# A change to a kernel

A Trainium2 kernel in Tile. Each change is traced through the code before it is run; then its result is given, and at the end why.

## The inputs

From the reference program:

~~~python
D_MODEL = 1024
BATCH = 1
SEQ = 256
DEPTH = 2
N_MEM = 256
N_Q_HEADS = 8
N_KV_HEADS = 2
HEAD_DIM = 64
Q_GROUP = N_Q_HEADS // N_KV_HEADS
WINDOW = 128
BLOCK = 128
ROT_DIM = HEAD_DIM // 4
ROPE_THETA = 500000.0
SSM_WIDTH = D_MODEL // 2
SSM_GROUP = 16
SSM_GROUPS = SSM_WIDTH // SSM_GROUP
SSM_STATE = 64
POOL_WINDOWS = (2, 4, 8, 16)
POOL_WIDTH = D_MODEL // 2
POOL_GROUP = POOL_WIDTH // len(POOL_WINDOWS)
X_HEADS = 4
X_HEAD_DIM = D_MODEL // X_HEADS
D_FF = 2816
N_EXPERTS = 8
TOP_K = 2
D_FF_EXPERT = 3584
N_BRANCHES = 3
Q_WIDTH = N_Q_HEADS * HEAD_DIM
KV_WIDTH = N_KV_HEADS * HEAD_DIM
ATTN_WIDTH = Q_WIDTH
SPLITS = (Q_WIDTH, Q_WIDTH + KV_WIDTH, Q_WIDTH + 2 * KV_WIDTH, Q_WIDTH + 2 * KV_WIDTH + SSM_WIDTH, Q_WIDTH + 2 * KV_WIDTH + SSM_WIDTH + POOL_WIDTH)
IN_WIDTH = SPLITS[-1] + N_BRANCHES * D_MODEL
DN_ALPHA = (2.0 * DEPTH) ** 0.25
DN_BETA = (8.0 * DEPTH) ** -0.25
N_DENSE = (DEPTH + 1) // 2
N_MOE = DEPTH // 2
LN_EPS = 1e-5
NEG_INF = -1e30
~~~

The reference program's inputs, by name, type and shape:

~~~text
x: float32 [1, 256, 1024]
mem: float32 [1, 256, 1024]
w_in: float32 [2, 1024, 4864]
b_gate: float32 [2, 3072]
attn_sinks: float32 [2, 8]
ssm_a_re: float32 [2, 32, 64]
ssm_a_im: float32 [2, 32, 64]
ssm_log_dt: float32 [2, 32]
ssm_b_re: float32 [2, 32, 64, 16]
ssm_b_im: float32 [2, 32, 64, 16]
ssm_c_re: float32 [2, 32, 16, 64]
ssm_c_im: float32 [2, 32, 16, 64]
ssm_d: float32 [2, 512]
ssm_w_glu: float32 [2, 512, 1024]
pool_w: float32 [2, 4, 128, 128]
pool_scale: float32 [2, 512]
w_br_attn: float32 [2, 512, 1024]
w_br_ssm: float32 [2, 512, 1024]
w_br_pool: float32 [2, 512, 1024]
w_o: float32 [2, 1024, 1024]
ln1_g: float32 [2, 1024]
ln1_b: float32 [2, 1024]
xa_wq: float32 [2, 1024, 1024]
xa_wkv: float32 [2, 1024, 2048]
xa_wo: float32 [2, 1024, 1024]
ln2_g: float32 [2, 1024]
ln2_b: float32 [2, 1024]
ffn_w_gu: float32 [1, 1024, 5632]
ffn_w_down: float32 [1, 2816, 1024]
moe_w_router: float32 [1, 1024, 8]
moe_b_router: float32 [1, 8]
moe_w_gu: float32 [1, 8, 1024, 7168]
moe_w_down: float32 [1, 8, 3584, 1024]
ln3_g: float32 [2, 1024]
ln3_b: float32 [2, 1024]
~~~

## The kernel

This version passes the check below. Parts that the changes do not touch are left out, as marked.

~~~python
import math
from contextlib import ExitStack
import numpy as np
import concourse.bass as bass
import concourse.tile as tile
from concourse import mybir
from concourse.bass import ds
from concourse._compat import with_exitstack
F32 = mybir.dt.float32
F32R = mybir.dt.float32r
I32 = mybir.dt.int32
AF = mybir.ActivationFunctionType
# ... lines 13 to 15 left out
P = 128
S = 256
D = 1024
KD = D // P
L = 2
CH = 2048
HC = 1024
# ... lines 23 to 25 left out
NT = 16
POOLW = (2, 4, 8, 16)
DFF = 2816
NFB = DFF // P
E = 8
# ... lines 31 to 52 left out
NCC = _o
# ... lines 54 to 75 left out
def _ws(w):
    k, n = w.shape
    a = w.reshape(k // P, P, n // P, P).transpose(1, 2, 0, 3).reshape(P, -1, CH)
    return a.transpose(1, 0, 2)
def _xs(w):
    k, n = w.shape
    a = w.reshape(k // P, P, n).transpose(1, 0, 2).reshape(P, -1, CH)
    return a.transpose(1, 0, 2)
def _pack_weights(d):
    out = []
    qperm = np.concatenate([np.concatenate([np.arange(HD) + HD * j, np.arange(HD) + HD * (4 + j)]) for j in range(4)])
    for l in range(L):
        w = d["w_in"][l]
        out.append(_ws(w[:, 768:1280]))
        out.append(_xs(w[:, 0:512][:, qperm]))
        out.append(_xs(w[:, 512:768]))
        out.append(_ws(w[:, 1280:1792]))
        wg = w[:, 1792:].reshape(D, 3, D)
        out.append(_ws(wg[:, 2]))
        out.append(_ws(d["w_br_pool"][l]))
        out.append(_ws(wg[:, 0]))
        out.append(_ws(wg[:, 1]))
        out.append(_ws(d["w_br_attn"][l][qperm]))
        wg = d["ssm_w_glu"][l].reshape(512, 2, 4, P).transpose(0, 2, 1, 3).reshape(512, 1024)
        out.append(_ws(wg))
# ... lines 101 to 108 stand in the diff
            out.append(_ws(wg))
            out.append(_xs(d["ffn_w_down"][0]))
    for e in range(E):
        wg = d["moe_w_gu"][0, e].reshape(KD, P, 2, NEB, 512).transpose(3, 2, 1, 0, 4)
        wg = wg.reshape(2 * NEB, P, KD, 512).reshape(2 * NEB, P, 2, CH).transpose(0, 2, 1, 3)
        out.append(wg.reshape(4 * NEB, P, CH))
        out.append(_xs(d["moe_w_down"][0, e]))
    return np.ascontiguousarray(np.concatenate(out, axis=0))
def _pack_params(d):
    r = np.zeros((L, P, NPC), np.float32)
    for l in range(L):
        def put(name, a):
            r[l, :, PC[name][0]:PC[name][1]] = a.reshape(P, -1)
        def st(a):
            return a.reshape(NT, P).T
        put("bg", d["b_gate"][l].reshape(24, P).T)
        put("psc", d["pool_scale"][l].reshape(4, P).T)
        put("dsk", d["ssm_d"][l].reshape(4, P).T)
        put("ar", st(d["ssm_a_re"][l]))
        put("ai", st(d["ssm_a_im"][l]))
        put("ldt", st(np.repeat(d["ssm_log_dt"][l][:, None], 64, axis=1)))
        put("snk", np.tile(d["attn_sinks"][l][None, :], (P, 1)))
        for nm, key, tr in (("bre", "ssm_b_re", False), ("bim", "ssm_b_im", False),
# ... lines 132 to 135 left out
            blk = np.zeros((NT, 2, 64, 2, 16), np.float32)
            a = a.reshape(NT, 2, 64, 16)
            blk[:, 0, :, 0] = a[:, 0]
            blk[:, 1, :, 1] = a[:, 1]
            put(nm, blk.reshape(NT, P, 32).transpose(1, 0, 2))
        put("pw", d["pool_w"][l].transpose(1, 0, 2))
    return r
# ... lines 143 to 162 stand in the diff
        if stop != "tap:" + name or lcur[0] != 0 or not cond:
            return
        n = int(np.prod(ap.shape[1:]))
        if ap.dtype != F32:
            ap = ap.bitcast(F32)
        dims = " ".join("abcd"[:len(ap.shape) - 1])
        if len(ap.shape) > 2:
            ap = ap.rearrange("p " + dims + " -> p (" + dims + ")")
# ... lines 171 to 177 stand in the diff
    cst = cp.tile([P, NCC], F32, name="cst")
    nc.sync.dma_start(cst, cst_in)
    def C(name):
        return cst[:, CC[name][0]:CC[name][1]]
    ident = C("id")
    def hi_of(dst, src, scale=1.0):
        A.activation(dst, src, AF.Copy, scale=scale)
    def lo_of(dst, src, hi):
        V.tensor_sub(dst, src, hi.bitcast(F32))
    pos = [0]
    def wnext(src=None):
        raw = fifo.tile([P, CH], F32, tag="raw", name="raw")
        if src is None:
            src = w_in[pos[0]]
            pos[0] += 1
        nc.sync.dma_start(raw, src)
        made = {}
        def get(c0, c1):
            h = c0 // HC
            if h not in made:
                hi = wsp.tile([P, HC], F32R, tag="whi", name="whi")
                lo = wsp.tile([P, HC], F32R, tag="wlo", name="wlo")
                r = raw[:, h * HC:(h + 1) * HC]
                hi_of(hi, r)
                lo_of(lo, r, hi)
                made[h] = (hi, lo)
            return [t[:, c0 - h * HC:c1 - h * HC] for t in made[h]]
        return get
    def mm3(ps, whi, wlo, xhi, xlo, first, last):
        T.matmul(ps, whi, xhi, start=first, stop=False)
        T.matmul(ps, whi, xlo, start=False, stop=False)
# ... lines 209 to 215 stand in the diff
        hi_of(hi, r3)
        lo_of(lo, r3, hi)
    def new_xt():
        return (xp.tile([P, KD, S], F32R, tag="xhi", name="xhi"),
                xp.tile([P, KD, S], F32R, tag="xlo", name="xlo"))
    def layer_norm(l, i, f, xt=True):
        with tc.tile_pool(name=f"ln{l}{i}", bufs=2, reuse_waits="tile") as lp:
            return layer_norm_in(l, i, f, xt, lp)
    def layer_norm_in(l, i, f, xt, lp):
        g = lp.tile([P, D], F32, name="lng", bufs=1)
        b = lp.tile([P, D], F32, name="lnb", bufs=1)
        nc.sync.dma_start(g, ln_in[l, 2 * i:2 * i + 1, :].to_broadcast([P, D]))
# ... lines 228 to 260 stand in the diff
    V.memset(halfpi, math.pi / 2)
    def ws_gemm(nob, kt, act, sink):
        per = 16 // kt
        w = None
        for ob in range(nob):
            if ob % per == 0:
                w = wnext()
            ps = psw.tile([P, 512], F32, tag="wk", name="ps")
# ... lines 269 to 272 left out
    def xs_step(accs, act, w, c0, k, nw, first, last):
        width = min(nw, 512)
        cols = [w(c0 + n * width, c0 + (n + 1) * width) for n in range(nw // width)]
        for m in range(2):
            ah = act[0][:, k, m * P:(m + 1) * P]
            al = act[1][:, k, m * P:(m + 1) * P]
            for n, (wh, wl) in enumerate(cols):
                T.matmul(accs[m][n], ah, wh, start=first, stop=False)
            for n, (wh, wl) in enumerate(cols):
                T.matmul(accs[m][n], ah, wl, start=False, stop=False)
            for n, (wh, wl) in enumerate(cols):
                T.matmul(accs[m][n], al, wh, start=False, stop=last)
    def xs_gemm(accs, act, kt, nw):
        w = None
        for k in range(kt):
            c0 = k * nw % CH
            if c0 == 0:
                w = wnext()
            xs_step(accs, act, w, c0, k, nw, k == 0, k == kt - 1)
# ... lines 292 to 303 stand in the diff
        V.scalar_tensor_tensor(r, n, -0.693359375, c, op0=ALU.mult, op1=ALU.add)
        V.scalar_tensor_tensor(r, n, 2.12194440e-4, r, op0=ALU.mult, op1=ALU.add)
        co = [1.0 / math.factorial(i) for i in range(9)]
        V.tensor_scalar(q, r, co[8], co[7], op0=ALU.mult, op1=ALU.add)
        for i in range(6, -1, -1):
            V.tensor_mul(q, q, r)
            V.tensor_scalar(q, q, co[i], None, op0=ALU.add)
# ... lines 311 to 317 stand in the diff
        return par
    def ssm_params(l, mp, par, b8, b4, b2):
        par2 = b8([P, NPC - NPK], F32, "par2")
        nc.sync.dma_start(par2, par_in[l, :, NPK:])
        def Q(name):
            if PC[name][0] < NPK:
# ... lines 324 to 338 stand in the diff
        V.scalar_tensor_tensor(rr, kk, -6.28125, th, op0=ALU.mult, op1=ALU.add)
        V.scalar_tensor_tensor(rr, kk, -0.0019350051879882812, rr, op0=ALU.mult, op1=ALU.add)
        V.scalar_tensor_tensor(rr, kk, -(TWO_PI - 6.28125 - 0.0019350051879882812), rr, op0=ALU.mult, op1=ALU.add)
        h, h2, sn, cs = t("s_h"), t("s_h2"), t("s_sn"), t("s_cs")
        V.tensor_scalar(h, rr, 0.5, None, op0=ALU.mult)
        V.tensor_mul(h2, h, h)
        sc = [(-1.0) ** i / math.factorial(2 * i + 1) for i in range(7)]
        cc = [(-1.0) ** i / math.factorial(2 * i) for i in range(8)]
        V.tensor_scalar(sn, h2, sc[6], sc[5], op0=ALU.mult, op1=ALU.add)
        for i in range(4, -1, -1):
            V.tensor_mul(sn, sn, h2)
            V.tensor_scalar(sn, sn, sc[i], None, op0=ALU.add)
        V.tensor_mul(sn, sn, h)
        V.tensor_scalar(cs, h2, cc[7], cc[6], op0=ALU.mult, op1=ALU.add)
# ... lines 353 to 355 left out
        are, aim, t1 = t("s_are"), t("s_aim"), t("s_t1")
        V.tensor_mul(aim, sn, cs)
        V.scalar_tensor_tensor(aim, aim, 2.0, r, op0=ALU.mult, op1=ALU.mult)
        V.tensor_mul(t1, sn, sn)
        V.tensor_scalar(t1, t1, -2.0, 1.0, op0=ALU.mult, op1=ALU.add)
        V.tensor_mul(are, t1, r)
        inv, num, fre, fim = t("s_inv"), t("s_num"), t("s_fre"), t("s_fim")
        V.tensor_mul(t1, Q("ar"), Q("ar"))
# ... lines 364 to 379 left out
        V.tensor_scalar(thi, tn, 65536.0, MAGIC, op0=ALU.mult, op1=ALU.add)
# ... lines 381 to 398 left out
        bt = []
        for i in range(4):
            ps = psa.tile([P, 512], F32, tag="acc", name="ps")
# ... lines 402 to 407 left out
        A.activation(nci.rearrange("p t c -> p (t c)"), Q("cim"), AF.Copy, scale=-1.0)
        cre = v3(Q("cre"))
        car = mp.tile([P, NT, 32], F32, name="car")
        nca = mp.tile([P, NT, 32], F32, name="nca")
        u = b2([P, NT, 32], "cm_u")
# ... lines 413 to 415 left out
        u = b2([P, NT, 32], "cm_u")
# ... lines 417 to 420 left out
        GP.memset(cb, 0.0)
        ps = psa.tile([P, 512], F32, tag="acc", name="ps")
        for i in range(NT):
            q, j = divmod(i, 4)
            o = ps[32 * j:32 * j + 32, 32 * q:32 * q + 32]
            T.matmul(o, bb[0][:, i, :], cre[:, i, :], start=True, stop=False, tile_position=(0, 32 * j))
            T.matmul(o, bb[1][:, i, :], nci[:, i, :], start=False, stop=True, tile_position=(0, 32 * j))
        for j in range(4):
            V.tensor_copy(cb[32 * j:32 * j + 32, :, 32 * j:32 * j + 32],
                          ps[32 * j:32 * j + 32, :P].rearrange("p (q c) -> p q c", q=4))
        bgh = mp.tile([P, 24], F32, name="bgh")
        V.tensor_scalar(bgh, Q("bg"), 0.5, None, op0=ALU.mult)
# ... lines 433 to 453 stand in the diff
            for m in range(2):
                A.copy(qkv[:, m, 0:512], accs[m][0])
                A.copy(qkv[:, m, 512:768], accs[m][1][:, :256])
                qk = qkv[:, m, 0:640].rearrange("p (h d) -> p h d", d=HD)
                t1, t2 = qk[:, :, 0:8], qk[:, :, 8:16]
                cs = C("cos")[:, m * 8:(m + 1) * 8].unsqueeze(1).to_broadcast([P, 10, 8])
                sn = C("sin")[:, m * 8:(m + 1) * 8].unsqueeze(1).to_broadcast([P, 10, 8])
                ra = wk2([P, 10, 8], "ra")
                rb = wk2([P, 10, 8], "rb")
                rc = wk2([P, 10, 8], "rc")
                V.tensor_mul(ra, t1, cs)
                V.tensor_mul(rb, t2, sn)
                V.tensor_sub(ra, ra, rb)
                V.tensor_mul(rb, t2, cs)
                V.tensor_mul(rc, t1, sn)
                V.tensor_add(t2, rb, rc)
                V.tensor_copy(t1, ra)
            up = b4([P, 4, S + 16], F32, "up")
            sa = b4([P, 4, S + 16], F32, "sa")
            sb = b4([P, 3, S + 16], F32, "sb")
            GP.memset(up[:, :, 0:16], 0.0)
            GP.memset(sa[:, :, 0:16], 0.0)
            GP.memset(sb[:, :, 0:16], 0.0)
            def up_sink(ob, ps):
                A.copy(up[:, ob, 16:], ps)
            ws_gemm(4, KD, xt, up_sink)
            V.tensor_add(sa[:, :, 16:], up[:, :, 16:], up[:, :, 15:S + 15])
            V.tensor_add(sb[:, :, 16:], sa[:, 1:4, 16:], sa[:, 1:4, 14:S + 14])
# ... lines 482 to 509 stand in the diff
            iota = C("iota")
            def ssm_half(hf):
                qs = (2 * hf, 2 * hf + 1)
                tabs = []
                for j in range(4):
                    ctab = wk.tile([P, 2, P], F32, tag="ctab", name="ctab", bufs=4)
                    stab = wk.tile([P, 2, P], F32, tag="stab", name="stab", bufs=4)
                    a = wk.tile([P, 2, P], F32, tag="ph_a", name="ph_a")
                    b = wk.tile([P, 2, P], F32, tag="ph_b", name="ph_b")
                    for tt, q in enumerate(qs):
                        GP.tensor_scalar(a[:, tt, :], iota, sp["thi"][:, 4 * q + j:4 * q + j + 1], None, op0=ALU.mult)
                    GP.tensor_scalar(b, a, MAGIC, MAGIC, op0=ALU.add, op1=ALU.subtract)
                    GP.tensor_sub(a, a, b)
                    for tt, q in enumerate(qs):
                        GP.tensor_scalar(b[:, tt, :], iota, sp["tlo"][:, 4 * q + j:4 * q + j + 1], None, op0=ALU.mult)
                    GP.tensor_add(a, a, b)
                    GP.tensor_scalar(b, a, MAGIC, MAGIC, op0=ALU.add, op1=ALU.subtract)
                    GP.tensor_sub(a, a, b)
                    A.activation(b, a, AF.Abs)
                    A.activation(stab, a, AF.Sin, scale=SIN_SCALE)
                    A.activation(ctab, b, AF.Sin, scale=-SIN_SCALE, bias=halfpi)
                    tabs.append((ctab, stab))
                    tap('ctab', ctab, hf == 0 and j == 0)
                    tap('stab', stab, hf == 0 and j == 0)
                sts = []
                for j in range(4):
                    ps = psa.tile([P, 512], F32, tag="acc", name="ps")
# ... lines 537 to 560 left out
                    sst = wk.tile([P, 2, 2, P + 1], F32, tag="sst", name="sst", bufs=4)
                    GP.memset(sst[:, :, :, 0:1], 0.0)
                    n1 = wk2([P, 2, 2, P], "sm1")
                    n2 = wk2([P, 2, 2, P], "sm2")
# ... lines 565 to 568 left out
                    sts.append(sst)
                for tt, q in enumerate(qs):
                    py = psa.tile([P, 512], F32, tag="acc", name="py")
                    T.matmul(py[:, :P], sp["cb"][:, q, :], us[:, q, 0, :], start=True, stop=False,
                             skip_group_check=True)
                    for c in range(2):
                        for par_ in range(2):
                            w = (sp["car"], sp["nca"], sp["cre"], sp["nci"])[2 * par_ + c]
# ... lines 577 to 580 left out
                    ysb = wk2([P, 2, P], "ysb")
                    V.scalar_tensor_tensor(ysb, us[:, q], Q("dsk")[:, q:q + 1],
                                           py[:, :S].rearrange("p (r j) -> p r j", r=2), op0=ALU.mult, op1=ALU.add)
                    A.activation(yg[:, q, :].rearrange("p (j r) -> p r j", r=2), ysb, AF.Gelu_apprx_tanh)
            for hf in range(2):
                ssm_half(hf)
# ... lines 587 to 593 stand in the diff
                    T.transpose(ps[:, j * P:(j + 1) * P], qkv[:, m, j * P:(j + 1) * P], ident)
                A.copy(qt[:, :, m * P:(m + 1) * P], ps.rearrange("p (j t) -> p j t", j=4))
            ps = psa.tile([P, 512], F32, tag="acc", name="ps")
# ... lines 597 to 604 stand in the diff
                nhb = 512 // kn
                pts = []
                for a in range(2):
                    s_sb = b4([P, 4, kn], F32, "att_s")
                    mx = sm.tile([P, 4], F32, tag="mx", name="mx")
                    for hb in range(4 // nhb):
                        ps = psa.tile([P, 512], F32, tag="acc", name="ps")
                        pv = ps.rearrange("p (h s) -> p h s", h=nhb)
                        for hh in range(nhb):
                            j = hb * nhb + hh
                            T.matmul(pv[:, hh, :], qt[64 * a:64 * a + 64, j, n * P:(n + 1) * P],
                                     kt_[64 * a:64 * a + 64, 0:kn], start=True, stop=True)
# ... lines 617 to 619 left out
                    snk = Q("snk")[:, 4 * a:4 * a + 4]
                    mm_ = sm.tile([P, 4], F32, tag="mm_", name="mm_")
                    nm = sm.tile([P, 4], F32, tag="nm", name="nm")
                    es_ = sm.tile([P, 4], F32, tag="es_", name="es_")
                    den = sm.tile([P, 4], F32, tag="den", name="den")
                    V.scalar_tensor_tensor(mm_, mx, 0.125, snk, op0=ALU.mult, op1=ALU.max)
                    V.tensor_scalar(nm, mm_, -1.0, None, op0=ALU.mult)
                    V.tensor_sub(es_, snk, mm_)
                    A.activation(es_, es_, AF.Exp)
# ... lines 629 to 633 left out
                    for h in range(4):
                        V.tensor_scalar(s_sb[:, h, :], s_sb[:, h, :], den[:, h:h + 1], None, op0=ALU.mult)
                    pt = b4([P, 4, n + 1, P], F32, "att_pt")
                    for hb in range(4 // nhb):
                        ps = psa.tile([P, 512], F32, tag="acc", name="ps")
                        for hh in range(nhb):
                            for b in range(n + 1):
                                c = (hh * (n + 1) + b) * P
                                T.transpose(ps[:, c:c + P], s_sb[:, hb * nhb + hh, b * P:(b + 1) * P], ident)
                        A.copy(pt[:, hb * nhb:(hb + 1) * nhb].rearrange("p h b t -> p (h b t)"), ps)
                    pts.append(pt)
                po = psa.tile([P, 512], F32, tag="acc", name="po")
                for a in range(2):
                    for j in range(4):
                        for b in range(n + 1):
                            T.matmul(po[64 * a:64 * a + 64, j * P:(j + 1) * P],
                                     qkv[:, b, 640 + 64 * a:640 + 64 * a + 64], pts[a][:, j, b, :],
                                     start=(b == 0), stop=(b == n))
                p3 = po.rearrange("p (j t) -> p j t", j=4)
                hi_of(o_hi[:, :, n * P:(n + 1) * P], p3)
                lo_of(o_lo[:, :, n * P:(n + 1) * P], p3, o_hi[:, :, n * P:(n + 1) * P])
# ... lines 655 to 660 stand in the diff
                    A.activation(gt[:, ob, :], ps, AF.Tanh, scale=0.5, bias=sp["bgh"][:, 8 * idx + ob:8 * idx + ob + 1])
                ws_gemm(8, KD, xt, sink)
                return gt
            def branch(gt, act, first):
                def sink(ob, ps):
# ... lines 666 to 672 stand in the diff
            gt = gates(2)
            mg = b8([P, 8, S], F32, "mg")
            branch(gt, (u_hi, u_lo), True)
# ... lines 676 to 697 stand in the diff
                                       op0=ALU.mult, op1=ALU.subtract)
            ws_gemm(8, 4, (y_hi, y_lo), glu_sink)
            branch(gt1, (h_hi, h_lo), False)
            tap('mg', mg)
            tap('hh', h_hi)
            g_hi = b8([P, 8, S], F32R, "g_hi")
            g_lo = b8([P, 8, S], F32R, "g_lo")
            for ob in range(8):
# ... lines 706 to 733 stand in the diff
                den = sm.tile([P, 4], F32, tag="xden", name="xden")
                for hb in range(2):
                    ps = psa.tile([P, 512], F32, tag="acc", name="ps")
                    pv = ps.rearrange("p (h s) -> p h s", h=2)
                    for hh in range(2):
                        h = 2 * hb + hh
                        for k in range(2):
                            T.matmul(pv[:, hh, :], qt[:, 2 * h + k, m * P:(m + 1) * P], kt_[:, 2 * h + k, :],
                                     start=(k == 0), stop=(k == 1))
                    V.tensor_reduce(mx[:, 2 * hb:2 * hb + 2], pv, axis=AX.X, op=ALU.max)
                    nm = sm.tile([P, 2], F32, tag="xnm", name="xnm")
                    V.tensor_scalar(nm, mx[:, 2 * hb:2 * hb + 2], -0.0625, None, op0=ALU.mult)
                    for hh in range(2):
                        h = 2 * hb + hh
                        A.activation(s_sb[:, h, :], pv[:, hh, :], AF.Exp, bias=nm[:, hh:hh + 1], scale=0.0625,
                                     accum_out=den[:, h:h + 1])
                V.reciprocal(den, den)
                for h in range(4):
                    V.tensor_scalar(s_sb[:, h, :], s_sb[:, h, :], den[:, h:h + 1], None, op0=ALU.mult)
                for b in range(2):
                    ps = psa.tile([P, 512], F32, tag="acc", name="ps")
# ... lines 755 to 762 stand in the diff
                for c in range(2):
                    for b in range(2):
                        T.matmul(pv[:, c, :], vv[:, b, (2 * h + c) * P:(2 * h + c + 1) * P], pt[:, b, h, :],
                                 start=(b == 0), stop=(b == 1))
                hs = o_hi[:, 2 * h:2 * h + 2, :]
                hi_of(hs, pv)
# ... lines 769 to 774 stand in the diff
            mp = es.enter_context(tc.tile_pool(name="ff", bufs=2, reuse_waits="tile"))
            base = pos[0]
            accs = acc4()
            hs = {}
            par = load_par(l + 1, sc)
            sp = ssm_params(l + 1, sc, par, *[lambda sh, *a, i=i: mp.tile(sh, F32, tag=f"sp{i}", name=a[-1], bufs=(1, 4, 1)[i])
                                         for i in range(3)])
            def down(i):
                w = wnext(w_in[base + NFB + i])
                act = hs.pop(i)
                for kk in range(2):
                    xs_step(accs, act, w, kk * D, kk, D, i == 0 and kk == 0, i == NFB // 2 - 1 and kk == 1)
            for hb in range(NFB):
                w = wnext(w_in[base + hb])
                ps = psw.tile([P, 512], F32, tag="wk", name="ps")
                for gu in range(2):
                    for k in range(KD):
                        c = (gu * KD + k) * P
                        mm3(ps[:, gu * S:(gu + 1) * S], *w(c, c + P), xt[0][:, k, :], xt[1][:, k, :],
                            k == 0, k == KD - 1)
                if hb % 2 == 0:
                    hh = mp.tile([P, 2, S], F32R, tag="hh", name="hh", bufs=3)
                    hl = mp.tile([P, 2, S], F32R, tag="hl", name="hl", bufs=3)
                    hs[hb // 2] = (hh, hl)
                hh, hl = hs[hb // 2]
                sl = mp.tile([P, S], F32, tag="sl", name="sl")
                A.activation(sl, ps[:, :S], AF.Silu)
                h = mp.tile([P, S], F32, tag="h", name="h")
                V.tensor_mul(h, sl, ps[:, S:])
                hi_of(hh[:, hb % 2, :], h)
                lo_of(hl[:, hb % 2, :], h, hh[:, hb % 2, :])
# ... lines 806 to 810 left out
    def moe(l, xt):
        with ExitStack() as es:
            mp = es.enter_context(tc.tile_pool(name="moe", bufs=1, reuse_waits="tile"))
            wk = es.enter_context(tc.tile_pool(name="moew", bufs=2, reuse_waits="tile"))
            psg = es.enter_context(tc.tile_pool(name="mpg", bufs=4, space=PSUM))
            psd = es.enter_context(tc.tile_pool(name="mpd", bufs=2, space=PSUM))
            pst = es.enter_context(tc.tile_pool(name="mpt", bufs=2, space=PSUM))
            wr = mp.tile([P, KD, E], F32, name="wr")
            nc.sync.dma_start(wr.rearrange("p k e -> p (k e)"), wr_in)
            br = mp.tile([P, E], F32, name="br")
# ... lines 821 to 834 left out
            sh = [P, 2, E]
            sh4 = [P, 2, E, E]
            def t(name, s=sh):
                return mp.tile(s, F32, name=name)
# ... lines 839 to 887 left out
            acc = mp.tile([P, 2, D], F32, name="macc")
            GP.memset(acc, 0.0)
            iota = C("iota")
            def prepare(slot_col):
# ... lines 892 to 900 left out
                for i, src in enumerate((xn_hi, xn_lo)):
                    for kq in range(2):
# ... lines 903 to 907 left out
                        dst = xg[i][:, 4 * kq:4 * kq + 4, :].rearrange("p k t -> p (k t)")
# ... lines 909 to 913 left out
            def gate_up(xg, src):
# ... lines 915 to 934 left out
                p3 = ps.rearrange("p (j t) -> p j t", j=4)
# ... lines 936 to 938 left out
            def down(pd, ht, nb, src):
                for c in range(2):
                    w = wnext(src(c))
                    for kk in range(2):
                        j = 2 * c + kk
                        st = nb == 0 and j == 0
# ... lines 945 to 950 left out
            def scatter(pd, pet, cw):
                y_hi = wk.tile([P, D], F32R, tag="myh", name="myh", bufs=1)
                y_lo = wk.tile([P, D], F32R, tag="myl", name="myl", bufs=1)
# ... lines 954 to 971 left out
            for e in range(E):
                xg, pet = nxt
                pd = None
                for nb in range(NEB):
# ... lines 976 to 981 left out
                    if nb == 0:
                        pd = [psd.tile([P, 512], F32, tag="dn", name="dn") for _ in range(2)]
# ... lines 984 to 992 left out
            with tc.If(n_max > P):
                with tc.For_i(0, E, 1) as i:
# ... lines 995 to 997 left out
                    s2 = wk.tile([P, 2, E], F32, tag="s2", name="s2", bufs=1)
                    c2 = wk.tile([P, 2, E], F32, tag="c2", name="c2", bufs=1)
                    se = wk.tile([P, 2], F32, tag="se", name="se", bufs=1)
                    ce = wk.tile([P, 2], F32, tag="ce", name="ce", bufs=1)
                    ohb = oh.unsqueeze(1).to_broadcast(sh)
# ... lines 1003 to 1008 left out
                    pd = [psd.tile([P, 512], F32, tag="dn", name="dn") for _ in range(2)]
                    for nb in range(NEB):
                        def src(off):
                            return lambda c: w_in[ds(base + off + c + i * NCE, 1)].rearrange("o p c -> (o p) c")
                        ht = gate_up(xg, src(4 * nb))
                        down(pd, ht, nb, src(4 * NEB + 2 * nb))
                    scatter(pd, pet, lambda m: ce[:, m:m + 1])
            layer_norm(l, 2, lambda m, n: acc[:, m, n * 512:(n + 1) * 512], xt=False)
            for m in range(2):
                nc.sync.dma_start(out[m * P:(m + 1) * P, :], x[:, m, :])
    dense = ExitStack()
# ... lines 1020 to 1026 stand in the diff
        dense.close()
    for l in range(L):
        lcur[0] = l
        if l == 0:
# ... lines 1031 to 1043 stand in the diff
            scp = tc.tile_pool(name="sc1", bufs=1, reuse_waits="tile")
            sc = scp.__enter__()
            xt, sp, par = ffn(l, xt, sc)
            if stop == "f0":
# ... lines 1048 to 1054 stand in the diff
    packed = _pack(inputs)
    nc = _bacc.Bacc("TRN2", target_bir_lowering=False, num_devices=1)
    arrays, args = {}, []
    for name in _INS:
        a = packed[name]
        arrays[f"in_{name}"] = a
        args.append(nc.dram_tensor(f"in_{name}", a.shape, mybir.dt.from_np(a.dtype), kind="ExternalInput").ap())
    args.append(nc.dram_tensor("out_0", (S, D), F32, kind="ExternalOutput").ap())
    with tile.TileContext(nc) as tc:
        tile_trunk(tc, *args)
    r = _run(nc, [arrays], core_ids=[0])
    return np.asarray(r.results[0]["out_0"]).reshape(1, S, D)
~~~

## The check

Each version is built for the chip and then run in the instruction-level simulator with its race detector on. The run must end, and the outputs must be finite and agree with the reference within bounds. A version can fail by a data race, a semaphore race, a deadlock, NaN or inf, wrong values, a read of memory that it has not written, or a refusal by the build. The simulator fills memory that was never written with NaN and refuses most reads of bytes that still belong to an earlier tile. Tile gives a tile its slot at its first write; tiles of one tag take their slots in the order in which the code first writes them, while other ready work may be reordered; a deadlock over slots is found when the kernel is built.

## Change 1, to the kernel above

~~~diff
--- before.py
+++ after.py
@@ -101,8 +101,9 @@
         out.append(_ws(d["w_br_ssm"][l]))
         out.append(_xs(d["w_o"][l]))
         out.append(_ws(d["xa_wkv"][l][:, :D]))
-        out.append(_xs(d["xa_wkv"][l][:, D:]))
         out.append(_ws(d["xa_wq"][l]))
+        out.append(_xs(d["xa_wkv"][l][:, D:D + 512]))
+        out.append(_xs(d["xa_wkv"][l][:, D + 512:]))
         out.append(_xs(d["xa_wo"][l]))
         if l == 0:
             wg = d["ffn_w_gu"][0].reshape(D, 2, NFB, P).transpose(0, 2, 1, 3).reshape(D, 2 * DFF)
@@ -143,20 +144,21 @@
 def _pack(inputs):
     d = {k: np.asarray(v) for k, v in inputs.items()}
     kt = lambda a: np.ascontiguousarray(a.reshape(S, KD, P).transpose(2, 1, 0).reshape(P, KD * S))
+    ln = np.stack([np.stack([d[f"ln{i}_{c}"][l] for i in (1, 2, 3) for c in "gb"]) for l in range(L)])
     return {
         "x": np.ascontiguousarray(d["x"][0].reshape(2, P, D).transpose(1, 0, 2).reshape(P, 2 * D)),
         "xt": kt(d["x"][0]),
         "memt": kt(d["mem"][0]),
         "w": _pack_weights(d),
         "par": _pack_params(d),
-        "ln": np.ascontiguousarray(np.stack([np.stack([d[f"ln{i}_{c}"][l] for i in (1, 2, 3) for c in "gb"])
-                                             for l in range(L)])),
+        "ln": np.ascontiguousarray(ln),
+        "lnt": np.ascontiguousarray(ln.reshape(L * 6, KD, P).transpose(2, 0, 1).reshape(P, L * 6 * KD)),
         "wr": np.ascontiguousarray(d["moe_w_router"][0].reshape(KD, P, E).transpose(1, 0, 2).reshape(P, KD * E)),
         "br": np.ascontiguousarray(np.tile(d["moe_b_router"][0][None, :], (P, 1))),
         "cst": _constants(),
     }
 @with_exitstack
-def tile_trunk(ctx, tc, x_in, xt_in, memt_in, w_in, par_in, ln_in, wr_in, br_in, cst_in, out, stop=None):
+def tile_trunk(ctx, tc, x_in, xt_in, memt_in, w_in, par_in, ln_in, lnt_in, wr_in, br_in, cst_in, out, stop=None):
     nc = tc.nc
     lcur = [0]
     def tap(name, ap, cond=True):
@@ -171,7 +173,7 @@
         nc.sync.dma_start(out.rearrange("(p r) d -> p (r d)", p=P)[:ap.shape[0], :n], ap)
     V, A, T, GP = nc.vector, nc.scalar, nc.tensor, nc.gpsimd
     cp = ctx.enter_context(tc.tile_pool(name="cp", bufs=1))
-    fifo = ctx.enter_context(tc.tile_pool(name="fifo", bufs=4))
+    fifo = ctx.enter_context(tc.tile_pool(name="fifo", bufs=3))
     wsp = ctx.enter_context(tc.tile_pool(name="wsp", bufs=3))
     xp = ctx.enter_context(tc.tile_pool(name="xp", bufs=1))
     sm = ctx.enter_context(tc.tile_pool(name="sm", bufs=2))
@@ -209,7 +211,7 @@
         T.matmul(ps, wlo, xhi, start=False, stop=last)
     x = xp.tile([P, 2, D], F32, name="x")
     nc.sync.dma_start(x.rearrange("p m d -> p (m d)"), x_in)
-    def split_dma(src, pool, hi, lo):
+    def split_dma(src, hi, lo):
         raw = fifo.tile([P, CH], F32, tag="raw", name="raw")
         nc.sync.dma_start(raw, src)
         r3 = raw.rearrange("p (k t) -> p k t", k=KD)
@@ -228,33 +230,47 @@
         nc.sync.dma_start(b, ln_in[l, 2 * i + 1:2 * i + 2, :].to_broadcast([P, D]))
         if xt:
             xhi, xlo = new_xt()
+        gt = lnt[:, l, 2 * i, :]
+        bt = lnt[:, l, 2 * i + 1, :]
+        ys = []
         for m in range(2):
             y = lp.tile([P, D], F32, tag="lny", name="lny")
+            ys.append(y)
+            st = sm.tile([P, 2, 6], F32, tag="bst", name="bst")
             for n in range(2):
                 V.scalar_tensor_tensor(y[:, n * 512:(n + 1) * 512], x[:, m, n * 512:(n + 1) * 512], ALPHA,
                                        f(m, n), op0=ALU.mult, op1=ALU.add)
-            st = sm.tile([P, 2, 6], F32, tag="bst", name="bst")
-            for n in range(2):
                 V.bn_stats(st[:, n, :], y[:, n * 512:(n + 1) * 512])
             mv = sm.tile([P, 2], F32, tag="bmv", name="bmv")
             V.bn_aggr(mv, st)
             rs = sm.tile([P, 1], F32, tag="brs", name="brs")
             ve = sm.tile([P, 1], F32, tag="bve", name="bve")
+            nb = sm.tile([P, 1], F32, tag="bnb", name="bnb")
             V.tensor_scalar(ve, mv[:, 1:2], EPS, None, op0=ALU.add)
             GP.tensor_tensor(rs, ve, mhalf, op=ALU.pow)
-            V.tensor_scalar(y, y, mv[:, 0:1], rs, op0=ALU.subtract, op1=ALU.mult)
-            V.tensor_mul(y, y, g)
-            V.tensor_add(x[:, m, :], y, b)
+            V.scalar_tensor_tensor(nb, mv[:, 0:1], -1.0, rs, op0=ALU.mult, op1=ALU.mult)
+            for n in range(2):
+                A.activation(y[:, n * 512:(n + 1) * 512], y[:, n * 512:(n + 1) * 512], AF.Identity, scale=rs, bias=nb)
             if xt:
                 for q in range(2):
                     pt = psa.tile([P, 512], F32, tag="acc", name="pt")
                     for k in range(4):
-                        T.transpose(pt[:, k * P:(k + 1) * P], x[:, m, (4 * q + k) * P:(4 * q + k + 1) * P], ident)
-                    p3 = pt.rearrange("p (k t) -> p k t", k=4)
+                        T.transpose(pt[:, k * P:(k + 1) * P], y[:, (4 * q + k) * P:(4 * q + k + 1) * P], ident)
+                    xf = lp.tile([P, 4, P], F32, tag="lnx", name="lnx")
+                    for k in range(4):
+                        kk = 4 * q + k
+                        A.activation(xf[:, k, :], pt[:, k * P:(k + 1) * P], AF.Identity, scale=gt[:, kk:kk + 1],
+                                     bias=bt[:, kk:kk + 1])
                     hs = xhi[:, 4 * q:4 * q + 4, m * P:(m + 1) * P]
-                    hi_of(hs, p3)
-                    lo_of(xlo[:, 4 * q:4 * q + 4, m * P:(m + 1) * P], p3, hs)
+                    hi_of(hs, xf)
+                    lo_of(xlo[:, 4 * q:4 * q + 4, m * P:(m + 1) * P], xf, hs)
+        E_ = GP if xt else V
+        for m in range(2):
+            E_.tensor_mul(ys[m], ys[m], g)
+            E_.tensor_add(x[:, m, :], ys[m], b)
         return (xhi, xlo) if xt else None
+    lnt = cp.tile([P, L, 6, KD], F32, name="lnt")
+    nc.sync.dma_start(lnt.rearrange("p l c k -> p (l c k)"), lnt_in)
     mhalf = cp.tile([P, 1], F32, name="mhalf")
     GP.memset(mhalf, -0.5)
     halfpi = cp.tile([P, 1], F32, name="halfpi")
@@ -292,12 +308,9 @@
     def acc4():
         t = [[psa.tile([P, 512], F32, tag="acc", name="acc") for _ in range(2)] for _ in range(2)]
         return t
-    def exact_exp(dst, src, shape, pool):
-        n = pool.tile(shape, F32, tag="ee_n", name="ee_n")
-        r = pool.tile(shape, F32, tag="ee_r", name="ee_r")
-        q = pool.tile(shape, F32, tag="ee_q", name="ee_q")
-        c = pool.tile(shape, F32, tag="ee_c", name="ee_c")
-        ni = pool.tile(shape, I32, tag="ee_i", name="ee_i")
+    def exact_exp(dst, src, t):
+        n, r, q, c, w = (t() for _ in range(5))
+        ni = w.bitcast(I32)
         V.tensor_scalar(c, src, -104.0, 89.0, op0=ALU.max, op1=ALU.min)
         V.tensor_scalar(n, c, 1.4426950408889634, MAGIC, op0=ALU.mult, op1=ALU.add)
         V.tensor_scalar(n, n, MAGIC, None, op0=ALU.subtract)
@@ -311,7 +324,7 @@
         V.tensor_scalar(n, n, 127.0, 0.0, op0=ALU.add, op1=ALU.max)
         V.tensor_scalar(n, n, 255.0, 8388608.0, op0=ALU.min, op1=ALU.mult)
         V.tensor_copy(ni, n)
-        V.tensor_mul(dst, q, ni.bitcast(F32))
+        V.tensor_mul(dst, q, w)
     def load_par(l, mp):
         par = mp.tile([P, NPK], F32, name="par")
         nc.sync.dma_start(par, par_in[l, :, 0:NPK])
@@ -324,15 +337,18 @@
                 return par[:, PC[name][0]:PC[name][1]]
             return par2[:, PC[name][0] - NPK:PC[name][1] - NPK]
         sh = [P, NT]
-        def t(name):
-            return mp.tile(sh, F32, name=name)
+        tmps = b8([P, 40, NT], F32, "tmps")
+        ntmp = [0]
+        def t(name=None):
+            ntmp[0] += 1
+            return tmps[:, ntmp[0] - 1, :]
         dt = t("s_dt")
-        exact_exp(dt, Q("ldt"), sh, mp)
+        exact_exp(dt, Q("ldt"), t)
         er, th = t("s_er"), t("s_th")
         V.tensor_mul(er, dt, Q("ar"))
         V.tensor_mul(th, dt, Q("ai"))
         r = t("s_r")
-        exact_exp(r, er, sh, mp)
+        exact_exp(r, er, t)
         kk, rr = t("s_k"), t("s_rr")
         V.tensor_scalar(kk, th, 1.0 / TWO_PI, MAGIC, op0=ALU.mult, op1=ALU.add)
         V.tensor_scalar(kk, kk, MAGIC, None, op0=ALU.subtract)
@@ -433,21 +449,26 @@
         return dict(bgh=bgh, r2=r2, thi=thi, tlo=tlo, bt=bt, cre=cre, nci=nci, car=car, nca=nca, cb=cb)
     def mixer(l, xt, sc, sp, par):
         with ExitStack() as es:
-            mp = es.enter_context(tc.tile_pool(name=f"mp{l}", bufs=1, reuse_waits="tile"))
+            wb = es.enter_context(tc.tile_pool(name=f"wb{l}", bufs=1, reuse_waits="tile"))
+            wag = tc.tile_pool(name=f"wa{l}", bufs=2, reuse_waits="tile", side="right")
+            wk = wag.__enter__()
             def Q(name):
                 return par[:, PC[name][0]:PC[name][1]]
-            wk = es.enter_context(tc.tile_pool(name=f"mw{l}", bufs=2, reuse_waits="tile"))
             def b4(shape, dt, name):
-                return wk.tile(shape, dt, tag="b4", name=name, bufs=9)
+                return wk.tile(shape, dt, tag="b4", name=name, bufs=5)
+            def act(shape, dt, name):
+                return wb.tile(shape, dt, tag="act", name=name, bufs=5)
             def b8(shape, dt, name):
-                return wk.tile(shape, dt, tag="b8", name=name, bufs=3)
+                return wb.tile(shape, dt, tag="b8", name=name, bufs=3)
             def wk2(shape, name):
-                return wk.tile(shape, F32, tag="t2", name=name, bufs=5)
+                return wk.tile(shape, F32, tag="t2", name=name, bufs=4)
+            def wk1(name):
+                return wb.tile([P, S], F32, tag="t1", name=name, bufs=4)
             us = b4([P, 4, 2, P], F32, "us")
             def us_sink(ob, ps):
                 V.tensor_copy(us[:, ob], ps.rearrange("p (j r) -> p r j", r=2))
             ws_gemm(4, KD, xt, us_sink)
-            qkv = mp.tile([P, 2, 768], F32, name="qkv")
+            qkv = wk.tile([P, 2, 768], F32, name="qkv", bufs=1)
             accs = acc4()
             xs_gemm([[accs[m][0]] for m in range(2)], xt, KD, 512)
             xs_gemm([[accs[m][1][:, :256]] for m in range(2)], xt, KD, 256)
@@ -482,28 +503,26 @@
             V.tensor_add(sa[:, 2:4, 16:], sb[:, 1:3, 16:], sb[:, 1:3, 12:S + 12])
             V.tensor_add(sb[:, 2:3, 16:], sa[:, 3:4, 16:], sa[:, 3:4, 8:S + 8])
             fin = [sa[:, 0], sb[:, 0], sa[:, 2], sb[:, 2]]
-            pd = b4([P, 4, S], F32, "pd")
             inv = C("inv").rearrange("p (g t) -> p g t", g=4)
             for g in range(4):
-                V.scalar_tensor_tensor(pd[:, g, 16:], fin[g][:, 32:], 1.0 / POOLW[g], up[:, g, 32:],
-                                       op0=ALU.mult, op1=ALU.subtract)
                 hd = wk2([P, 16], "hd")
                 V.tensor_mul(hd, fin[g][:, 16:32], inv[:, g, :])
-                V.tensor_sub(pd[:, g, 0:16], hd, up[:, g, 16:32])
-            u_hi = b4([P, 4, S], F32R, "u_hi")
-            u_lo = b4([P, 4, S], F32R, "u_lo")
+                V.tensor_sub(up[:, g, 16:32], hd, up[:, g, 16:32])
+                V.scalar_tensor_tensor(up[:, g, 32:], fin[g][:, 32:], 1.0 / POOLW[g], up[:, g, 32:],
+                                       op0=ALU.mult, op1=ALU.subtract)
+            u_hi = act([P, 4, S], F32R, "u_hi")
+            u_lo = act([P, 4, S], F32R, "u_lo")
             for g in range(4):
                 ps = psa.tile([P, 512], F32, tag="acc", name="ps")
-                T.matmul(ps[:, :S], Q("pw")[:, g * P:(g + 1) * P], pd[:, g, :], start=True, stop=True)
+                T.matmul(ps[:, :S], Q("pw")[:, g * P:(g + 1) * P], up[:, g, 16:], start=True, stop=True)
                 pcs = Q("psc")[:, g:g + 1]
                 A.activation(u_hi[:, g, :], ps[:, :S], AF.Copy, scale=pcs)
                 V.scalar_tensor_tensor(u_lo[:, g, :], ps[:, :S], pcs, u_hi[:, g, :].bitcast(F32),
                                        op0=ALU.mult, op1=ALU.subtract)
             tap('uh', u_hi)
-            tap('pd', pd)
             if sp is None:
                 sp = ssm_params(l, sc, par, b8, b4, wk2)
-            yg = b4([P, 4, S], F32, "yg")
+            yg = act([P, 4, S], F32, "yg")
             tap('r2', sp['r2'])
             tap('thi', sp['thi'])
             tap('tlo', sp['tlo'])
@@ -587,7 +606,7 @@
             tap('yg', yg)
             tap('us', us)
             qt = b4([P, 4, S], F32, "qt")
-            kt_ = mp.tile([P, S], F32, name="kt_")
+            kt_ = wk.tile([P, S], F32, name="kt_", bufs=1)
             for m in range(2):
                 ps = psa.tile([P, 512], F32, tag="acc", name="ps")
                 for j in range(4):
@@ -597,8 +616,8 @@
             for m in range(2):
                 T.transpose(ps[:, m * P:(m + 1) * P], qkv[:, m, 512:640], ident)
             A.copy(kt_, ps[:, :S])
-            o_hi = b4([P, 4, S], F32R, "o_hi")
-            o_lo = b4([P, 4, S], F32R, "o_lo")
+            o_hi = act([P, 4, S], F32R, "o_hi")
+            o_lo = act([P, 4, S], F32R, "o_lo")
             for n in range(2):
                 kn = P * (n + 1)
                 msk = C("m0") if n == 0 else C("m1")
@@ -655,6 +674,7 @@
             tap('oh', o_hi)
             tap('ol', o_lo)
             tap('qkv', qkv)
+            wag.__exit__(None, None, None)
             def gates(idx):
                 gt = b8([P, 8, S], F32, "gate")
                 def sink(ob, ps):
@@ -666,7 +686,7 @@
                     if first:
                         V.scalar_tensor_tensor(mg[:, ob, :], gt[:, ob, :], 1.0, ps, op0=ALU.add, op1=ALU.mult)
                     else:
-                        t = wk2([P, S], "brt")
+                        t = wk1("brt")
                         V.scalar_tensor_tensor(t, gt[:, ob, :], 1.0, ps, op0=ALU.add, op1=ALU.mult)
                         V.tensor_add(mg[:, ob, :], mg[:, ob, :], t)
                 ws_gemm(8, 4, act, sink)
@@ -676,22 +696,22 @@
             gt = gates(0)
             gt1 = gates(1)
             branch(gt, (o_hi, o_lo), False)
-            y_hi = b4([P, 4, S], F32R, "y_hi")
-            y_lo = b4([P, 4, S], F32R, "y_lo")
+            y_hi = act([P, 4, S], F32R, "y_hi")
+            y_lo = act([P, 4, S], F32R, "y_lo")
             for q in range(4):
                 hi_of(y_hi[:, q, :], yg[:, q, :])
                 lo_of(y_lo[:, q, :], yg[:, q, :], y_hi[:, q, :])
-            h_hi = b4([P, 4, S], F32R, "h_hi")
-            h_lo = b4([P, 4, S], F32R, "h_lo")
+            h_hi = act([P, 4, S], F32R, "h_hi")
+            h_lo = act([P, 4, S], F32R, "h_lo")
             hold = []
             def glu_sink(ob, ps):
                 if ob % 2 == 0:
                     hold.append(ps)
                     return
                 j = ob // 2
-                th = wk2([P, S], "glt")
+                th = wk1("glt")
                 A.activation(th, ps, AF.Tanh, scale=0.5)
-                gv = wk2([P, S], "glv")
+                gv = wk1("glv")
                 V.scalar_tensor_tensor(gv, th, 1.0, hold.pop(), op0=ALU.add, op1=ALU.mult)
                 hi_of(h_hi[:, j, :], gv, 0.5)
                 V.scalar_tensor_tensor(h_lo[:, j, :], gv, 0.5, h_hi[:, j, :].bitcast(F32),
@@ -706,28 +726,22 @@
                 hi_of(g_hi[:, ob, :], mg[:, ob, :], 0.5)
                 V.scalar_tensor_tensor(g_lo[:, ob, :], mg[:, ob, :], 0.5, g_hi[:, ob, :].bitcast(F32),
                                        op0=ALU.mult, op1=ALU.subtract)
+            kvg = tc.tile_pool(name=f"kv{l}", bufs=1, reuse_waits="tile", side="right")
+            kv = kvg.__enter__()
+            m_hi = kv.tile([P, KD, S], F32R, name="m_hi")
+            m_lo = kv.tile([P, KD, S], F32R, name="m_lo")
+            split_dma(memt_in, m_hi, m_lo)
             accs = acc4()
             xs_gemm(accs, (g_hi, g_lo), KD, D)
-        return layer_norm(l, 0, lambda m, n: accs[m][n])
-    def cross(l, get_xt):
+        return layer_norm(l, 0, lambda m, n: accs[m][n]), kvg, kv, m_hi, m_lo
+    def cross(l, xt, kvg, mp, m_hi, m_lo):
         with ExitStack() as es:
-            mp = es.enter_context(tc.tile_pool(name=f"xa{l}", bufs=1, reuse_waits="tile"))
             wk = es.enter_context(tc.tile_pool(name=f"xw{l}", bufs=2, reuse_waits="tile"))
-            m_hi = mp.tile([P, KD, S], F32R, name="m_hi")
-            m_lo = mp.tile([P, KD, S], F32R, name="m_lo")
-            split_dma(memt_in, mp, m_hi, m_lo)
             kt_ = mp.tile([P, KD, S], F32, name="xkt")
             ws_gemm(8, KD, (m_hi, m_lo), lambda ob, ps: A.copy(kt_[:, ob, :], ps))
-            vv = mp.tile([P, 2, D], F32, name="xvv")
-            accs = acc4()
-            xs_gemm(accs, (m_hi, m_lo), KD, D)
-            for m in range(2):
-                for n in range(2):
-                    A.copy(vv[:, m, n * 512:(n + 1) * 512], accs[m][n])
-            xt = get_xt()
-            qt = mp.tile([P, KD, S], F32, name="xqt")
+            qt = wk.tile([P, KD, S], F32, name="xqt", bufs=1)
             ws_gemm(8, KD, xt, lambda ob, ps: A.copy(qt[:, ob, :], ps))
-            pt = mp.tile([P, 2, 4, S], F32, name="xpt")
+            pt = wk.tile([P, 2, 4, S], F32, name="xpt", bufs=1)
             for m in range(2):
                 s_sb = wk.tile([P, 4, S], F32, tag="xs", name="xs")
                 mx = sm.tile([P, 4], F32, tag="xmx", name="xmx")
@@ -755,8 +769,14 @@
                     for h in range(4):
                         T.transpose(ps[:, h * P:(h + 1) * P], s_sb[:, h, b * P:(b + 1) * P], ident)
                     A.copy(pt[:, b, :, m * P:(m + 1) * P], ps.rearrange("p (h t) -> p h t", h=4))
-            o_hi = mp.tile([P, KD, S], F32R, name="xo_hi")
-            o_lo = mp.tile([P, KD, S], F32R, name="xo_lo")
+            vv = mp.tile([P, 2, D], F32, name="xvv")
+            for n in range(2):
+                va = [psa.tile([P, 512], F32, tag="acc", name="acc") for _ in range(2)]
+                xs_gemm([[va[0]], [va[1]]], (m_hi, m_lo), KD, 512)
+                for m in range(2):
+                    A.copy(vv[:, m, n * 512:(n + 1) * 512], va[m])
+            o_hi = wk.tile([P, KD, S], F32R, name="xo_hi", bufs=1)
+            o_lo = wk.tile([P, KD, S], F32R, name="xo_lo", bufs=1)
             for h in range(4):
                 ps = psa.tile([P, 512], F32, tag="acc", name="ps")
                 pv = ps.rearrange("p (c t) -> p c t", c=2)
@@ -769,6 +789,7 @@
                 lo_of(o_lo[:, 2 * h:2 * h + 2, :], pv, hs)
             accs = acc4()
             xs_gemm(accs, (o_hi, o_lo), KD, D)
+        kvg.__exit__(None, None, None)
         return layer_norm(l, 1, lambda m, n: accs[m][n])
     def ffn(l, xt, sc):
         with ExitStack() as es:
@@ -1020,7 +1041,7 @@
     psa = dense.enter_context(tc.tile_pool(name="psa", bufs=5, space=PSUM))
     psw = dense.enter_context(tc.tile_pool(name="psw", bufs=3, space=PSUM))
     xt = new_xt()
-    split_dma(xt_in, xp, *xt)
+    split_dma(xt_in, *xt)
     def finish():
         for m in range(2):
             nc.sync.dma_start(out[m * P:(m + 1) * P, :], x[:, m, :])
@@ -1031,13 +1052,15 @@
             scp = tc.tile_pool(name="sc0", bufs=1, reuse_waits="tile")
             sc, sp = scp.__enter__(), None
             par = load_par(0, sc)
-        xt = mixer(l, xt, sc, sp, par)
+        xt, *kv = mixer(l, xt, sc, sp, par)
         scp.__exit__(None, None, None)
         if (stop or "").startswith("tap:"):
+            kv[0].__exit__(None, None, None)
             return dense.close()
         if stop == f"m{l}":
+            kv[0].__exit__(None, None, None)
             return finish()
-        xt = cross(l, lambda: xt)
+        xt = cross(l, xt, *kv)
         if stop == f"c{l}":
             return finish()
         if l == 0:
@@ -1048,7 +1071,7 @@
                 return finish()
     dense.close()
     moe(L - 1, xt)
-_INS = ["x", "xt", "memt", "w", "par", "ln", "wr", "br", "cst"]
+_INS = ["x", "xt", "memt", "w", "par", "ln", "lnt", "wr", "br", "cst"]
 def kernel(**inputs):
     import concourse.bacc as _bacc
     from concourse.bass_utils import run_bass_kernel_spmd as _run
~~~

### Trace

1. The hunks in order.
 - `_pack_weights`: `xa_wq` now precedes V, and V is split into two `_xs` halves.
 - `_pack`, signature and `_INS`: a new `lnt` input.
 - `fifo` goes from 4 to 3 buffers; `split_dma` loses `pool`.
 - `layer_norm_in`: both `y` tiles stay live, ScalarE normalizes, gain and bias are applied after the transpose from `lnt`, and GpSimd or VectorE updates `x`.
 - `exact_exp` takes an allocator `t`; `ni` becomes a bitcast of `w`.
 - `ssm_params`: a tile `tmps` from `b8`, with slices handed out by `t`.
 - `mixer`: pools `wb` (left) and `wa` (right); tags `b4` 5, `act` 5, `b8` 3, `t2` 4, `t1` 4; `pd` is merged into `up`; `wag` exits early; `kv` opens late.
 - `cross`: K, then Q, scores, V by halves, output.
 - Main: `xt, *kv` is passed on.

2. Does the weight stream match? K uses `ws_gemm(8, KD, ...)`, per = 2, so 4 chunks of 2048 columns. Q takes 4 more. Each V half is 1024x512, packed as 8*512 = 4096 columns per partition, which is 2 chunks. `xs_gemm(..., KD, 512)` has c0 = 0, 512, 1024, 1536, then 0 at k=4, so it fetches at k=0 and k=4. At k=2, c0 = 1024 gives h = 1. Two halves take 4 chunks, and `xa_wo` follows with 4. The stream order equals the pack order.

3. Is `lnt` indexed correctly? `ln` has shape (L, 6, D). The reshape to (12, 8, 128) and transpose give [p, l*6+c, k], and the tile is [P, L, 6, KD]. `2 * i` is the gain and `2 * i + 1` the bias. The DMA is traced before any layer norm call. After the transpose, partitions are features, so a per-partition scale `gt[:, kk:kk + 1]` is the right operand.

4. Does layer norm compute the same value? nb = -mean*rs, and Identity gives y*rs + nb. The transposes read `y` in SBUF; the multiply by `g` in place follows them in the code, so Tile orders it as a write after reads. `E_` is GpSimd only on `ys`, `g`, `b` and `x`, all SBUF, so the engine rule on PSUM is kept. `lny` has 2 buffers for the 2 live tiles. This closes.

5. Is the in-place pool step ordered correctly? `up[:, g, 16:32]` is replaced after `hd` is made. `fin` reads only `sa` and `sb`, computed before. `up[:, g, 32:]` reads itself element for element. The matmul reads `up[:, g, 16:]`, 256 columns. This gives the former `pd` values.

6. Do the mixer tags fit? `act`: `u_hi, u_lo, yg, o_hi, o_lo` fill 5 slots. `y_hi` and `y_lo` follow the pool branch, which is the last reader of `u`. `h_hi` takes the slot of `yg`, read just before by `hi_of` and `lo_of`. `h_lo` takes that of `o_hi` or `o_lo`, both read by `branch(gt, (o_hi, o_lo), False)` earlier. In `b4`, attention holds `qt` and two each of `att_s` and `att_pt`: 5. For n=1 the older ones are free. `b8` with 3 buffers holds `par2` and `tmps` together. Later `mg`, gate 0 and gate 1 occupy three; `g_hi` and `g_lo` follow the gates' last readers. No cycle shows in this pool on the printed lines.

7. PSUM in `cross`: `va` takes 2 of the 5 `acc` slots, each released after `A.copy`. At the end `acc4()` takes 4, leaving one for the layer norm transposes. This holds.

8. `ssm_params` has a second caller. In `ffn`: `*[lambda sh, *a, i=i: mp.tile(sh, F32, tag=f"sp{i}", name=a[-1], bufs=(1, 4, 1)[i])`. The parameter order is `b8, b4, b2`, so `b8` is i=0: tag `sp0`, one buffer. No hunk touches this line. Can `par2` and `tmps` both hold a slot of `sp0`?
 - `par2 = b8([P, NPC - NPK], F32, "par2")` is written by `nc.sync.dma_start(par2, ...)`, which takes the only slot.
 - `tmps = b8([P, 40, NT], F32, "tmps")` is first written in `exact_exp(dt, Q("ldt"), t)`, by `V.tensor_scalar(c, src, -104.0, 89.0, ...)`. That write needs the slot, so it waits for the release of `par2`, after all its accessors.

9. Do accessors of `par2` depend on `tmps`? The column order of `PC` and `NPK` is left out. `Q` serves from `par2` every name at or past `NPK`. The mixer reads only `psc`, `pw`, `dsk` and `snk` from `par`, so the rest are the candidates for `par2`: `ldt`, `ar`, `ai`, `bg` and the four B/C blocks. If `ldt` is there, the first write of `tmps` itself reads `par2`. If `cre` is there, `T.matmul(o, bb[0][:, i, :], cre[:, i, :], ...)` reads `par2` together with `bb`, which should follow from `fre` and `fim`, slices of `tmps`. Either way `par2` cannot be released before `tmps` exists, and `tmps` cannot exist before `par2` is released.

10. Could reordering open it? Only if every reader of `par2` is independent of `tmps`; for instance `bgh` from `bg` alone. With four blocks of 512 columns to place and `ar`, `ai`, `ldt` used only here, that arrangement is unlikely. Before the change the temporaries came from `mp.tile(sh, F32, name=name)`, each under its own name in `sc`, so `sp0` carried `par2` alone.

11. Remaining points. How many `t()` calls fall in lines left out is unseen; the printed ones number 27 of 40. Whether `thi`, `tlo` or `r2` come from `t` is also unseen. The right-side pools nest: `wag` exits before `kv` opens, and `kvg` exits at the end of `cross`.

12. Layer 0's mixer gives `b8` three buffers and should schedule; the `ffn` call gives it one, for two tiles that live together. That slot cycle holds on any schedule under the likely parameter layout, and it is found while the kernel is built, ahead of any numeric fault. The forecast is a deadlock over tag `sp0`.

Verdict before the run: it deadlocks (chance of passing: 5 in 100).

### Result

The version deadlocked.

~~~text
DeadlockException: Deadlock detected!
Tile sst_6899 (needed by I-6900, InstMemset from kernel.py::581) is waiting for a slot of tag 'sst' (without tag= or offset=, a tile's tag is its name) of pool 'wa1' (bufs=4); all of that tag's slots are held by sst_6681, sst_6709, sst_6737, sst_6765.
Tile tmps_4011 (needed by I-4012, InstTensorScalarPtr from kernel.py::314) is waiting for a slot of tag 'sp0' of pool 'ff' (bufs=1); all of that tag's slots are held by par2_4009.
Tile raw_4817 (needed by I-4818, InstDMACopy from kernel.py::195) is waiting for a slot of tag 'raw' (without tag= or offset=, a tile's tag is its name) of pool 'fifo' (bufs=3); all of that tag's slots are held by raw_4651, raw_4685, raw_4752.
Tile whi_4669 (needed by I-4671, InstActivation from kernel.py::186) is waiting for a slot of tag 'whi' (without tag= or offset=, a tile's tag is its name) of pool 'wsp' (bufs=3); all of that tag's slots are held by whi_4487, whi_4503, whi_4653.
If the tiles on a line above must be live at the same time, raise bufs= for their tag or give some of them another tag.
  line 1086, in kernel: with tile.TileContext(nc) as tc:
~~~

## Trying a fix

Steps 8 and 9 found it: `tmps_4011` waits for the one slot of `sp0` in pool `ff`, held by `par2_4009`. The `sst`, `raw` and `whi` lines likely follow from it. `tmps` needs its own slot; `sc`, where the temporaries stood, also outlives any returned slice.

~~~diff
--- before.py
+++ after.py
@@ -338,5 +338,5 @@
             return par2[:, PC[name][0] - NPK:PC[name][1] - NPK]
         sh = [P, NT]
-        tmps = b8([P, 40, NT], F32, "tmps")
+        tmps = mp.tile([P, 40, NT], F32, name="tmps")
         ntmp = [0]
         def t(name=None):
~~~

Both callers pass `sc` as `mp`, so `par2` and `tmps` no longer share a tag, and `sp0` holds `par2` alone. The cost is 2560 bytes per partition in `sc`, while `fifo` gives back 8192. Slices kept for the mixer stay live. The remaining risk is the space total in the mixer, or a second slot cycle behind the reported `sst`, `raw` or `whi` waits; a pass is likely. Chance of passing: 84 in 100.

The patched version passed the check.

The patched version passes the check; it was not run on a chip. The patch cures the fault and adds no order. That `sst`, `raw` and `whi` were consequences fits the run, as those waits cleared too. It gives up part of the change: `tmps` stays in `sc` for that pool's life. That `sp0` holds `par2` alone and that slices are returned rest on left-out lines. A second `sp0` slot in `ffn` would end this wait too, given the room.

## Why change 1 failed

The deciding rule, that tiles of one tag share its `bufs` slots, stands in the message; that a tile takes its slot at its first write stands in the check's description. On the printed lines, the version before the change drew only `par2` from the first allocator, so one slot was enough in `ffn`, while the temporaries lay in `sc` under tags of their own. In the mixer of layer 0, `b8` has `bufs=3`, which gave both tiles room.

On a chip. The build stops while the instructions are being ordered, so no program exists and nothing reaches a chip.

The trace in hindsight. The forecast was right. Step 8 decided it, by following the untouched `ffn` lambda into the changed `ssm_params`; step 9 closed the circle through the readers of `par2`. Step 10 says the old temporaries came "each under its own name": true of `t(name)`, but the five in `exact_exp` used tags `ee_n`, `ee_r`, `ee_q`, `ee_c` and `ee_i`, shared by both calls. Steps 9 and 10 rest on the left-out `PC` and `NPK` layout; the result settles that the held slot is `par2`. Step 9 says the mixer reads only `psc`, `pw`, `dsk` and `snk` from `par` and counts `cre` among the candidates for `par2`; it missed that `ssm_params` returns `cre`, made by `cre = v3(Q("cre"))`, and that the mixer of layer 1 reads `sp["cre"]` after pool `ff` has closed, so `cre` more likely lies in `par`. Step 11's count of 27 printed `t()` slices holds, and the patched version keeps 40 slices, so the left-out calls fit in the passing run.

To carry over. When a shared helper draws one more tile from an allocator passed in by its callers, check the `bufs` of that tag at each call site, including callers the diff does not touch, against the tiles that must be live together.
